# A change to a kernel

A Trainium2 kernel in raw Bass. Each change is traced through the code before it is run; then its result is given, and at the end why.

## The inputs

From the reference program:

~~~python
D_MODEL = 1024
BATCH = 1
SEQ = 256
DEPTH = 1
N_META = 16
D_SSM = D_MODEL // 2
SSM_GROUP = 16
N_SSM_GROUPS = D_SSM // SSM_GROUP
SSM_STATE = 64
D_CONV = D_MODEL // 2
CONV_WIDTH = 31
N_EXPERTS = 32
TOP_K = 4
D_EXPERT = D_MODEL
SWIGLU_LIMIT = 7.0
SWIGLU_ALPHA = 1.702
RMS_EPS = 1e-6
LN_EPS = 1e-5
DT_MIN = 1e-3
DT_MAX = 1e-1
D_IN_PROJ = D_SSM + 2 * D_CONV + 2 * D_MODEL
kernel_name = "hybrid_s5_conformer_moe_block"
~~~

The reference program's inputs, by name, type and shape:

~~~text
x: float32 [1, 256, 1024]
meta_tokens: float32 [16, 1024]
norm_mix_g: float32 [1, 1024]
w_in: float32 [1, 1024, 3584]
ssm_a_re: float32 [1, 32, 64]
ssm_a_im: float32 [1, 32, 64]
ssm_log_dt: float32 [1, 32]
ssm_b_re: float32 [1, 32, 64, 16]
ssm_b_im: float32 [1, 32, 64, 16]
ssm_c_re: float32 [1, 32, 16, 64]
ssm_c_im: float32 [1, 32, 16, 64]
ssm_d: float32 [1, 512]
w_s5_lin: float32 [1, 512, 1024]
w_s5_gate: float32 [1, 512, 1024]
conv_dw_w: float32 [1, 31, 1, 512]
conv_dw_b: float32 [1, 512]
conv_ln_g: float32 [1, 512]
conv_ln_b: float32 [1, 512]
w_conv_out: float32 [1, 512, 1024]
w_out: float32 [1, 1024, 1024]
norm_ffn_g: float32 [1, 1024]
router_w: float32 [1, 1024, 32]
router_b: float32 [1, 32]
w_gate_up: float32 [1, 32, 1024, 2048]
b_gate_up: float32 [1, 32, 2048]
w_down: float32 [1, 32, 1024, 1024]
b_down: float32 [1, 32, 1024]
norm_final_g: float32 [1024]
~~~

## The kernel

This version passes the check below. Parts that the changes do not touch are left out, as marked.

~~~python
from contextlib import ExitStack
import numpy as np
import concourse.bass as bass
from concourse import mybir
F32 = mybir.dt.float32
BF16 = mybir.dt.bfloat16
I32 = mybir.dt.int32
ALU = mybir.AluOpType
ACT = mybir.ActivationFunctionType
AX_X = mybir.AxisListType.X
P = 128
D = 1024
KT = D // P
S = 256
ST = S // P
META = 16
L = S + META
DS = D // 2
MT = DS // P
PM = MT - 1
NB = 16
QB = NB // MT
TAPS = 31
HALO = TAPS - 1 - META
EXP = 32
TOPK = 4
BS = 64
NBLK = EXP + (S * TOPK) // BS - 1
NBC = NBLK + 1
PAIR = 2
NPAIR = KT // PAIR
AHEAD = 2
TURNS = 5
EPS_RMS, EPS_LN = 1e-6, 1e-5
LIMIT, ALPHA = 7.0, 1.702
SLOT = 2048
NSLOT = 12
MSLOT = 7
NCK = L // 2
MC = META // 2
SC = S // 2
NPH = 26
SH = 4
TG = (TAPS + SH - 1) // SH
CW = HALO + L + 2
XW = S + SH * (TG - 1)
MAGIC = 1.5 * 2.0 ** 23
TWO_PI = (6.28125, 0.0019350051879882812, 3.0199159819567e-07)
LN2 = (0.693359375, -2.12194440e-4)
BIG = 9999.0
def build(nc, T, out):
    with ExitStack() as ctx:
        def sb(name, shape, dt=F32):
            return ctx.enter_context(nc.sbuf_tensor(name, shape, dt))
        def sem(name):
            return ctx.enter_context(nc.semaphore(name))
        Y_AT = NSLOT * SLOT
        G_AT = Y_AT + MT * S
        B_AT = G_AT + QB * L
        A_AT = B_AT + KT * L
# ... lines 61 to 65 left out
        early = sb("early", [P, 2048 + 2 * QB * L])
# ... lines 67 to 70 left out
        rW = sb("rW", [P, 1024])
        def view(r, at, *dims, rows=P, dt=F32):
            n = 1
            for d in dims:
# ... lines 75 to 130 left out
        h2 = view(rX, 0, ST, D)
# ... lines 132 to 138 left out
        hf = view(late, 0, ST, D)
# ... lines 140 to 143 left out
        hp = view(rC, 0, 3, ST, D, dt=BF16)
# ... lines 145 to 176 left out
        nbb = view(rC, 3072 + 512, P, rows=EXP)
        ident = sb("ident", [P, P])
        ones = sb("ones", [P, P])
        invc = sb("invc", [P, P])
# ... lines 181 to 206 left out
        ps = ctx.enter_context(nc.psum_tensor("ps", [P, 8, 512], F32))
# ... lines 208 to 217 left out
        h_tr, h_raw, gmix_in, gmix_tr = sem("h_tr"), sem("h_raw"), sem("gmix_in"), sem("gmix_tr")
        h_scaled, u_scaled, gmix_cols = sem("h_scaled"), sem("u_scaled"), sem("gmix_cols")
        par_tr, par_cols, disc_rows = sem("par_tr"), sem("par_cols"), sem("disc_rows")
        disc_tr, phases, sines, etab = sem("disc_tr"), sem("phases"), sem("sines"), sem("etab")
        bc_ready, bc_tr, bc_cols = sem("bc_ready"), sem("bc_tr"), sem("bc_cols")
        k_mm, drive_mm, drive_sb, drive_used = sem("k_mm"), sem("drive_mm"), sem("drive_sb"), sem("drive_used")
        kf_ready, states, y_mm, ya_ready = sem("kf_ready"), sem("states"), sem("y_mm"), sem("ya_ready")
        mm, mm_act, mm_dve, wo_used = sem("mm"), sem("mm_act"), sem("mm_dve"), sem("wo_used")
        glu, mean_mm, centred, squared, var_mm = (sem("glu"), sem("mean_mm"), sem("centred"), sem("squared"),
                                                  sem("var_mm"))
        var_ready, ln_root, ln_ready, conv_act = sem("var_ready"), sem("ln_root"), sem("ln_ready"), sem("conv_act")
        merge_ready, h2_ready, hf_ready = sem("merge_ready"), sem("h2_ready"), sem("hf_ready")
        h2T_act, h2T_dve, part1, rest1, part2, parts = (sem("h2T_act"), sem("h2T_dve"), sem("part1"), sem("rest1"),
                                                        sem("part2"), sem("parts"))
        logit_mm, top1, exps, masks, count_mm, pos_ready = (sem("logit_mm"), sem("top1"), sem("exps"), sem("masks"),
                                                            sem("count_mm"), sem("pos_ready"))
        plan_tr, plan_cols, plan_mm, plan_sel, plan = (sem("plan_tr"), sem("plan_cols"), sem("plan_mm"),
                                                       sem("plan_sel"), sem("plan"))
        onehot_ready, gather_mm, xT_ready = sem("onehot_ready"), sem("gather_mm"), sem("xT_ready")
        gu_done, dn_done, g1_ready, sg_ready, act_ready = (sem("gu_done"), sem("dn_done"), sem("g1_ready"),
                                                           sem("sg_ready"), sem("act_ready"))
        wsel_ready, act_tr, sel_tr, actT_ready, selT_ready = (sem("wsel_ready"), sem("act_tr"), sem("sel_tr"),
                                                              sem("actT_ready"), sem("selT_ready"))
        y_ready, scattered, blk_step, l1_ready = sem("y_ready"), sem("scattered"), sem("blk_step"), sem("l1_ready")
        stored, bq_zero, bgu_in, rw_in, bias_parts = (sem("stored"), sem("bq_zero"), sem("bgu_in"), sem("rw_in"),
# ... lines 243 to 262 left out
        N_IN, N_LOADS = len(in_cols), len(loads)
        PE_ORDER = []
# ... lines 265 to 269 left out
        def slot(n, dims):
            return view(ring, (n % MSLOT) * SLOT, *dims)
        USES = ["act"] * (2 * N_IN) + ["dve"] * (2 * KT)
        S5_USE, CO_USE = 2 * N_IN, 2 * N_IN + KT
        BANK = [4, 5, 6, 7, 0, 1]
        def bank(use):
            return BANK[(use - S5_USE) % 6]
        def emptied(eng, use):
            who = USES[use]
            eng.wait_ge(mm_act if who == "act" else mm_dve, USES[:use + 1].count(who))
        def used_up(eng, n):
            if n < N_IN:
                eng.wait_ge(mm, 2 * n + 2)
            elif n < N_IN + 4:
                eng.wait_ge(mm, S5_USE + 4 * ((n - N_IN) // 2 + 1))
            else:
                eng.wait_ge(mm, CO_USE + 4 * (n - N_IN - 3))
        gsl = [[view(ring, n * PAIR * SLOT, PAIR * SLOT) for n in range(NPAIR)] for odd in range(2)]
        gsl[1][0], gsl[1][1] = view(late, 0, PAIR * SLOT), view(early, 0, PAIR * SLOT)
        DN_AT, DN_ODD = KT * SLOT, KT * 1024
        dsl = [[view(ring, DN_AT + odd * DN_ODD + h * 4096, 4096) for h in range(2)] for odd in range(2)]
        def gu_rows(e, n):
            rows = T["w_gate_up"][0, e].rearrange("o (p k) n -> p (o k) n", k=KT)
            return rows[:, PAIR * n:PAIR * n + PAIR, :].rearrange("p k n -> p (k n)")
        def dn_rows(e, h):
            rows = T["w_down"][0, e].rearrange("o (h p j) n -> p (o h) (j n)", h=2, j=4)
            return rows[:, h, :]
        block = ctx.enter_context(nc.Block())
        @block.sync
        def _(sp):
            sp.dma_start(xin[0:P, 0, :], T["x"][0, 0:P, :]).then_inc(x_in[0], 16)
            sp.dma_start(xin[0:P, 1, :], T["x"][0, P:S, :]).then_inc(x_in[1], 16)
            def load(n):
                if n >= MSLOT:
                    used_up(sp, n - MSLOT)
                dims = (KT, 256) if n < N_IN else (MT, 512)
                sp.dma_start(slot(n, dims), loads[n]).then_inc(slot_in[n % MSLOT], 16)
            def whole(tail):
                sp.nop().then_inc(tail, 16)
            def first_gu(e, n):
                sp.dma_start(gsl[e][n], gu_rows(slice(e, e + 1), n)).then_inc(gu_in[e][n], 16)
            def first_dn(e, h):
                sp.dma_start(dsl[e][h], dn_rows(slice(e, e + 1), h)).then_inc(dn_in[e][h], 16)
            for n in range(2):
                load(n)
# ... lines 315 to 319 left out
            for name, at, n in (("ssm_d", 8, 4), ("conv_dw_b", 12, 4), ("conv_ln_g", 16, 4), ("conv_ln_b", 20, 4),
                                ("norm_ffn_g", 24, 8)):
                sp.dma_start(rows1[at:at + n, :], T[name].rearrange("o (m p) -> (o m) p", p=P)).then_inc(rows_in, 16)
            for n in range(2, 4):
                load(n)
# ... lines 325 to 338 left out
            sp.dma_start(taps, T["conv_dw_w"][0].rearrange("j o c -> (j o) c")[:, PM * P:].rearrange("j p -> p j"),
                         allow_slow_non_contiguous=True).then_inc(taps_in, 16)
            for n in range(N_IN, N_IN + 3):
                load(n)
            sp.wait_ge(drive_mm, MT)
            sp.dma_start(h2[:, 0, :], T["x"][0, 0:P, :]).then_inc(xres_in, 16)
            sp.dma_start(h2[:, 1, :], T["x"][0, P:S, :]).then_inc(xres_in, 16)
            for n in range(N_IN + 3, N_IN + 5):
                load(n)
            def load_wo(n):
                sp.dma_start(wo[n], wout[:, 2 * n:2 * n + 2, :]).then_inc(wo_in[n], 16)
# ... lines 350 to 362 left out
            for n in range(1, 4):
                load_wo(n)
            first_gu(0, 3)
            whole(gu_tail)
            used_up(sp, N_IN + 1)
            first_gu(0, 0)
            sp.wait_ge(ln_ready, 1)
            sp.dma_start(gffn, T["norm_ffn_g"][0:1, :].to_broadcast([P, D])).then_inc(late_in, 16)
            used_up(sp, N_IN + 3)
            first_gu(0, 1)
            used_up(sp, N_IN + 5)
            first_gu(0, 2)
            sp.wait_ge(wo_used, 2)
            first_dn(1, 0)
            sp.wait_ge(y_ready, 1)
            for h in range(2):
                sp.dma_start(ysb[64 * h:64 * h + EXP, :], T["b_down"][0, :, 512 * h:512 * h + 512]).then_inc(bdown_in, 16)
            sp.wait_ge(wo_mm, 2 * ST)
            first_dn(1, 1)
            whole(dn_tail)
            sp.wait_ge(parts, 2 * ST)
            first_gu(1, 0)
            sp.wait_ge(count_mm, 1)
            first_gu(1, 1)
            sp.wait_ge(plan, 1)
            def used_by(e):
                return sp.value_load(blk_last[0:1, bass.ds(e, 1)], min_val=0, max_val=NBLK - 1)
            def load_gu(e, odd, first, until, last):
                for n in range(first, until):
                    sp.wait_ge(gu_done, last * KT + PAIR * (n + 1))
                    sp.dma_start(gsl[odd][n], gu_rows(bass.ds(e, 1), n)).then_inc(gu_in[odd][n], 16)
                if until == NPAIR:
                    whole(gu_tail)
            def load_dn(e, odd, last):
                for h in range(2):
                    sp.wait_ge(dn_done, last * KT + 4 * (h + 1))
                    sp.dma_start(dsl[odd][h], dn_rows(bass.ds(e, 1), h)).then_inc(dn_in[odd][h], 16)
                whole(dn_tail)
            def load_last(last, before):
                e, odd = EXP - 1, (EXP - 1) % 2
                load_gu(e, odd, AHEAD, NPAIR - 1, last)
                sp.wait_ge(gu_done, last * KT + KT)
                rows = gu_rows(slice(e, e + 1), NPAIR - 1)
                sp.dma_start(gsl[odd][NPAIR - 1][:, 0:SLOT], rows[:, 0:SLOT]).then_inc(gu_in[odd][NPAIR - 1], 16)
                sp.dma_start(gsl[odd][NPAIR - 1][:, SLOT:], rows[:, SLOT:]).then_inc(gu_tail, 16)
                sp.wait_ge(dn_done, before * KT + 4)
                sp.dma_start(dsl[odd][0], dn_rows(slice(e, e + 1), 0)).then_inc(dn_in[odd][0], 16)
                sp.wait_ge(dn_done, before * KT + KT)
                rows = dn_rows(slice(e, e + 1), 1)
                sp.dma_start(dsl[odd][1][:, 0:SLOT], rows[:, 0:SLOT]).then_inc(dn_in[odd][1], 16)
                sp.dma_start(dsl[odd][1][:, SLOT:], rows[:, SLOT:]).then_inc(dn_tail, 16)
# ... lines 414 to 418 left out
            def in_step(e, odd):
                load_dn(e + 1, 1 - odd, used_by(e - 1))
                last = used_by(e)
                load_gu(e + 1, 1 - odd, AHEAD, NPAIR, last)
                load_gu(e + 2, odd, 0, AHEAD, last)
# ... lines 424 to 439 left out
            for c in range(ST):
                sp.wait_ge(result[c], 1)
                sp.dma_start(out[0, c * P:(c + 1) * P, :], h2[:, c, :]).then_inc(stored, 16)
            sp.wait_ge(stored, 16 * ST)
        @block.gpsimd
        def _(pool):
            n = [0]
            def link(ins):
                n[0] += 1
                ins.then_inc(pool_step, 1)
                pool.wait_ge(pool_step, n[0])
            link(nc.gpsimd.memset(ident[:, :], 0.0))
            nc.gpsimd.affine_select(out=ident[:, :], in_=ident[:, :], compare_op=ALU.not_equal, fill=1.0, base=0,
                                    pattern=[[-1, P]], channel_multiplier=1).then_inc(consts, 1)
            nc.gpsimd.memset(ones[:, :], 1.0).then_inc(consts, 1)
            nc.gpsimd.memset(invc[:, :], 1.0 / DS).then_inc(consts, 1)
            nc.gpsimd.iota(pidx[:, :], pattern=[[0, 1]], base=0, channel_multiplier=1,
                           allow_small_or_imprecise_dtypes=True).then_inc(consts, 1)
            nc.gpsimd.iota(expo[:, :], pattern=[[1, 17]], base=0, channel_multiplier=0,
                           allow_small_or_imprecise_dtypes=True).then_inc(consts, 1)
            link(nc.gpsimd.memset(seg[:, :], 1.0))
            link(nc.gpsimd.affine_select(out=seg[:, :], in_=seg[:, :], compare_op=ALU.is_ge, fill=0.0, base=0,
                                         pattern=[[-16, 8]], channel_multiplier=1))
            nc.gpsimd.affine_select(out=seg[:, :], in_=seg[:, :], compare_op=ALU.is_ge, fill=0.0, base=15,
                                    pattern=[[16, 8]], channel_multiplier=-1).then_inc(consts, 1)
            nc.gpsimd.memset(cin[:, :, 0:HALO], 0.0)
            nc.gpsimd.memset(cin[:, :, HALO + L:CW], 0.0).then_inc(consts, 1)
            pool.wait_ge(h_tr, KT)
            pool.wait_ge(sumsq, 1)
            pool.wait_ge(disc_rows, 1)
            pool.wait_ge(h_scaled, KT)
            nc.gpsimd.memset(bq, 0.0).then_inc(bq_zero, 1)
            def tap_matrices(m):
                nc.gpsimd.tensor_tensor(wtap, sel32[:, :].unsqueeze(1).unsqueeze(1).to_broadcast([P, TG, MT, 32]),
                                        cw[:, :, MT * m:MT * m + MT].unsqueeze(3).to_broadcast([P, TG, MT, 32]),
                                        ALU.mult).then_inc(taps_ready, 1)
            pool.wait_ge(cw_ready, 1)
            tap_matrices(0)
            pool.wait_ge(mm_act, 12)
            nc.gpsimd.tensor_tensor(cin[:, :, HALO:HALO + L], cin[:, :, HALO:HALO + L], cgate, ALU.mult
                                    ).then_inc(glu, 1)
            for m in range(1, PM):
                pool.wait_ge(conv_mm, m)
                tap_matrices(m)
            pool.wait_ge(shifts, 16 * MT * SH)
            pool.wait_ge(conv_dve, 1)
            link(nc.gpsimd.memset(upper, 1.0))
            nc.gpsimd.affine_select(out=upper, in_=upper, compare_op=ALU.is_gt, fill=0.0, base=0,
                                    pattern=[[1, P]], channel_multiplier=-1).then_inc(late_consts, 1)
            nc.gpsimd.memset(onesb, 1.0).then_inc(late_consts, 1)
            nc.gpsimd.iota(slots, pattern=[[0, 2], [1, BS]], base=0, channel_multiplier=0,
                           allow_small_or_imprecise_dtypes=True).then_inc(late_consts, 1)
            nc.gpsimd.iota(blks, pattern=[[1, NBC]], base=0, channel_multiplier=0,
                           allow_small_or_imprecise_dtypes=True).then_inc(late_consts, 1)
            link(nc.gpsimd.memset(tri, 1.0))
            nc.gpsimd.affine_select(out=tri, in_=tri, compare_op=ALU.is_ge, fill=0.0, base=0,
                                    pattern=[[1, EXP]], channel_multiplier=-1).then_inc(late_consts, 1)
            pool.wait_ge(ln_ready, 1)
            nc.gpsimd.memset(ebias, 0.0).then_inc(late_consts, 1)
            pool.wait_ge(merge_ready, KT)
            nc.gpsimd.memset(selT, 0.0).then_inc(late_consts, 1)
            pool.wait_ge(bias_parts, 1)
            nc.gpsimd.memset(ysb, 0.0).then_inc(y_ready, 1)
            for c in range(ST):
                for a in range(2):
                    pool.wait_ge(part1, 2 * c + a + 1)
                    at = slice(512 * a, 512 * a + 512)
                    nc.gpsimd.tensor_tensor(hf[:, c, at], hf[:, c, at], hp[:, 0, c, at], ALU.subtract).then_inc(rest1, 1)
                for a in range(2):
                    pool.wait_ge(part2, 2 * c + a + 1)
                    at = slice(512 * a, 512 * a + 512)
                    nc.gpsimd.tensor_tensor(hp[:, 2, c, at], hf[:, c, at], hp[:, 1, c, at], ALU.subtract).then_inc(parts, 1)
        @block.scalar
        def _(act):
            n = [0]
            def link(ins):
                n[0] += 1
                ins.then_inc(act_step, 1)
                act.wait_ge(act_step, n[0])
            act.dma_start(xin[0:META, 2, :], T["meta_tokens"]).then_inc(x_in[2], 16)
            act.dma_start(rows1[0:8, :], T["norm_mix_g"].rearrange("o (m p) -> (o m) p", p=P)).then_inc(gmix_in, 16)
            act.dma_start(ldt, T["ssm_log_dt"].rearrange("o (b g) -> (o b) g", g=2)).then_inc(par_in, 16)
            act.dma_start(arow[:, 2, :], T["ssm_a_re"].rearrange("o (b g) p -> (o b) (g p)", g=2)).then_inc(par_in, 16)
            act.dma_start(arow[:, 3, :], T["ssm_a_im"].rearrange("o (b g) p -> (o b) (g p)", g=2)).then_inc(par_in, 16)
# ... lines 524 to 533 left out
            def empty_z(z):
# ... lines 535 to 539 left out
                elif z < 12:
                    m = 2 * ((z - 4) // 4) + z % 2
                    if (z - 4) % 4 < 2:
                        ins = nc.scalar.copy(cin[:, m, HALO:HALO + L], ps[:, b, 0:L])
                    else:
                        ins = nc.scalar.activation(cgate[:, m, :], ps[:, b, 0:L], ACT.Sigmoid)
                else:
                    ins = nc.scalar.activation(gates[:, z - 12, :], ps[:, b, 0:S], ACT.Sigmoid)
                ins.then_inc(mm_act, 1)
            def empty_drive(m):
                act.wait_ge(drive_mm, m + 1)
                if m >= 2:
                    act.wait_ge(drive_used, m - 1)
                nc.scalar.copy(drive[m % 2].rearrange("p r j n -> p j r n"),
                               ps[:, 4:8, 0:L].rearrange("p j (r n) -> p j r n", n=NCK)).then_inc(drive_sb, 1)
            def gelu(m):
                act.wait_ge(y_mm, m + 1)
                nc.scalar.activation(ya[:, m, :].rearrange("p (n t) -> p t n", t=2),
                                     ps[:, 2 + 2 * (m // 2), (m % 2) * S:(m % 2) * S + S].rearrange(
                                         "p (t n) -> p t n", n=SC), ACT.Gelu).then_inc(ya_ready, 1)
            def sine_tables():
                act.wait_ge(phases, 1)
                nc.scalar.activation(es[:, :, :], phase, ACT.Sin).then_inc(sines, 1)
                nc.scalar.activation(ec[:, :, :], phase, ACT.Sin, scale=0.5).then_inc(sines, 1)
            def empty_bc():
                act.wait_ge(bc_tr, 24)
                for r in range(2):
                    nc.scalar.copy(bT[:, 2 * r:2 * r + 2, :, :].rearrange("p a m c -> p (a m c)"),
                                   ps[:, 4 + 2 * r:6 + 2 * r, :].rearrange("p a c -> p (a c)")).then_inc(bc_cols, 1)
                nc.scalar.copy(cT.rearrange("p r b c -> p (r b c)"), ps[:, 2:4, :].rearrange("p a c -> p (a c)")
                               ).then_inc(bc_cols, 1)
# ... lines 571 to 588 left out
            def s5_gate(k):
                act.wait_ge(mm, S5_USE + k + 1)
                if k >= 2:
                    act.wait_ge(merge_ready, k - 1)
                nc.scalar.activation(sig[:, k % 2, :], ps[:, bank(S5_USE + k), S:2 * S], ACT.Sigmoid
                                     ).then_inc(gated, 1)
# ... lines 595 to 608 left out
            for c in range(ST):
                act.wait_ge(h2_tr, 2 * c + 1)
                nc.scalar.copy(h2T[:, 0:4, c * P:(c + 1) * P], ps[:, 2 * c, :].rearrange("p (k t) -> p k t", t=P)
                               ).then_inc(h2T_act, 1)
                act.wait_ge(h2_ready, 2 * c + 2)
                nc.scalar.activation(squares, h2[:, c, :], ACT.Square, accum_out=ss[:, c:c + 1]).then_inc(sumsq, 1)
                act.wait_ge(ms_ready, 2 + c)
                nc.scalar.activation(ss[:, 9 + c:10 + c], ss[:, 6 + c:7 + c], ACT.Sqrt).then_inc(root, 1)
                for a in range(2):
                    act.wait_ge(hf_ready, 2 * c + a + 1)
                    nc.scalar.copy(hp[:, 0, c, 512 * a:512 * a + 512], hf[:, c, 512 * a:512 * a + 512]).then_inc(part1, 1)
                for a in range(2):
                    act.wait_ge(rest1, 2 * c + a + 1)
                    nc.scalar.copy(hp[:, 1, c, 512 * a:512 * a + 512], hf[:, c, 512 * a:512 * a + 512]).then_inc(part2, 1)
                act.wait_ge(top1, c + 1)
                nc.scalar.activation(ex[:, c, :], lg[:, c, :], ACT.Exp, bias=rs1[:, c:c + 1]).then_inc(exps, 1)
                if c == 0:
                    link(nc.scalar.activation(ss[:, 15:16], ss[:, 14:15], ACT.Sqrt))
            act.wait_ge(gather_mm, 1)
            nc.scalar.copy(xT, ps[:, 3, :].rearrange("p (k s) -> p k s", s=BS)).then_inc(xT_ready, 1)
            act.wait_ge(plan, 1)
            total = act.value_load(blk_until[0:1, EXP - 1:EXP], min_val=EXP, max_val=NBLK)
            nc.scalar.copy(ss[:, 15:16], ss[:, 14:15]).then_inc(table, 1)
            def one_block(i):
                act.wait_ge(table, 2 * i + 1)
# ... lines 634 to 658 left out
            act.wait_ge(final_scale, 1)
            nc.scalar.activation(h2[:, 0, :], scaled[:, 0, :], ACT.Copy, scale=ss[:, 12:13]).then_inc(result[0], 1)
        @block.vector
        def _(dve):
            n = [0]
            def link(ins):
                n[0] += 1
                ins.then_inc(dve_step, 1)
                dve.wait_ge(dve_step, n[0])
            def rsqrt(at, width):
                a, r, o, t = (ss[:, k + at:k + at + width] for k in (6, 9, 12, 9))
                link(nc.vector.reciprocal(o, r))
                link(nc.vector.tensor_tensor(t, a, o, ALU.mult))
                link(nc.vector.tensor_tensor(t, t, o, ALU.mult))
                link(nc.vector.tensor_scalar(t, t, -0.5, 1.5, ALU.mult, ALU.add))
                link(nc.vector.tensor_tensor(o, o, t, ALU.mult))
# ... lines 675 to 692 left out
            def wrap(x, k):
                link(nc.vector.tensor_scalar(k, x, 1.0 / (2 * np.pi), MAGIC, ALU.mult, ALU.add))
                link(nc.vector.tensor_scalar(k, k, -MAGIC, None, ALU.add))
                for c in TWO_PI:
                    link(nc.vector.scalar_tensor_tensor(x, k, -c, x, ALU.mult, ALU.add))
                link(nc.vector.tensor_scalar(x, x, -3.1415925, 3.1415925, ALU.max, ALU.min))
# ... lines 699 to 737 left out
            TT = nc.vector.tensor_tensor
# ... lines 739 to 809 left out
                def e1(t):
                    return t[:, bs, 0:17].unsqueeze(3).to_broadcast([P, 8, 17, 8])
                def e2(t):
                    return t[:, bs, 17:25].unsqueeze(2).to_broadcast([P, 8, 17, 8])
                def grid(t):
                    return t.rearrange("p j (a b) -> p j a b", b=8)
# ... lines 816 to 870 left out
            link(TT(cptmp, crb, aib, ALU.mult))
            TT(cp[:, 1, :, :, :], cp[:, 1, :, :, :], cptmp, ALU.subtract).then_inc(cp_ready, 1)
            recurrence(1)
            tables(1)
# ... lines 875 to 897 left out
            def s5_merge(n):
                use = S5_USE + n
                dve.wait_ge(gated, n + 1)
                dve.wait_ge(mm, use + 1)
                link(TT(mtmp, ps[:, bank(use), 0:S], sig[:, n % 2, :], ALU.mult))
                nc.vector.engine_nop().then_inc(mm_dve, 1)
                TT(merged[:, n, :], mtmp, gates[:, n, :], ALU.mult).then_inc(merge_ready, 1)
                dve.wait_ge(merge_ready, n + 1)
# ... lines 906 to 915 left out
            link(nc.vector.tensor_copy(bp, bgu))
            link(TT(bgu, bgu, bp, ALU.subtract))
            link(nc.vector.tensor_copy(bg2, bgu))
            link(TT(bgu, bgu, bg2, ALU.subtract))
            link(nc.vector.tensor_copy(bp[32:64, :], bg2[32:64, :]))
            link(nc.vector.tensor_copy(bp[64:96, :], bgu[64:96, :]))
# ... lines 922 to 928 left out
            def second_norm(c):
                for h in range(2):
                    dve.wait_ge(wo_mm, 2 * c + h + 1)
                    part = h2[:, c, 512 * h:512 * h + 512]
                    TT(part, part, ps[:, 4 + 2 * c + h, :], ALU.add).then_inc(h2_ready, 1)
                dve.wait_ge(h2_ready, 2 * c + 2)
# ... lines 935 to 937 left out
                dve.wait_ge(sumsq, 2 + c)
                nc.vector.tensor_scalar(ss[:, 6 + c:7 + c], ss[:, c:c + 1], 1.0 / D, EPS_RMS, ALU.mult, ALU.add
                                        ).then_inc(ms_ready, 1)
                dve.wait_ge(root, 2 + c)
                rsqrt(c, 1)
                for a in range(2):
                    ks = slice(4 * a, 4 * a + 4)
                    nc.vector.scalar_tensor_tensor(hf[:, c, :].rearrange("t (k p) -> t k p", p=P)[:, ks, :],
                                                   h2[:, c, :].rearrange("t (p k) -> t k p", k=KT)[:, ks, :],
                                                   ss[:, 12 + c:13 + c],
                                                   gffn.rearrange("t (p k) -> t k p", k=KT)[:, ks, :], ALU.mult, ALU.mult
                                                   ).then_inc(hf_ready, 1)
            def choose(c):
                dve.wait_ge(logit_mm, c + 1)
                link(nc.vector.scalar_tensor_tensor(lg[:, c, :], ps[:, 2 * c, 0:EXP], ss[:, 12 + c:13 + c], rb,
                                                    ALU.mult, ALU.add))
                link(nc.vector.max(v8[:, c, :], lg[:, c, :]))
                nc.vector.tensor_scalar(rs1[:, c:c + 1], v8[:, c, 0:1], -1.0, None, ALU.mult).then_inc(top1, 1)
                v4 = v8[:, c, TOPK - 1:TOPK].to_broadcast([P, EXP])
                TT(eq[:, c, :], lg[:, c, :], v4, ALU.is_equal)
                link(TT(gt[:, c, :], lg[:, c, :], v4, ALU.is_gt))
                nc.vector.tensor_reduce(rs1[:, 2 + c:3 + c], gt[:, c, :], AX_X, ALU.add)
                link(nc.vector.tensor_tensor_scan(ce[:, c, :], ones[:, 0:EXP], eq[:, c, :], 0.0, ALU.mult, ALU.add))
                link(nc.vector.tensor_scalar(rs1[:, 4 + c:5 + c], rs1[:, 2 + c:3 + c], -1.0, float(TOPK), ALU.mult,
                                             ALU.add))
                link(nc.vector.scalar_tensor_tensor(ce[:, c, :], ce[:, c, :], rs1[:, 4 + c:5 + c], eq[:, c, :],
                                                    ALU.is_le, ALU.mult))
                link(TT(mask[:, c, :], gt[:, c, :], ce[:, c, :], ALU.add))
                nc.vector.tensor_copy(maskb[:, c, :], mask[:, c, :]).then_inc(masks, 1)
                link(nc.vector.tensor_scalar(posm[:, c, :], mask[:, c, :], -BIG, BIG, ALU.mult, ALU.add))
            def weigh(c):
                dve.wait_ge(exps, c + 1)
                link(TT(ex[:, c, :], ex[:, c, :], mask[:, c, :], ALU.mult))
                link(nc.vector.tensor_reduce(rs1[:, 6 + c:7 + c], ex[:, c, :], AX_X, ALU.add))
                link(nc.vector.reciprocal(rs1[:, 8 + c:9 + c], rs1[:, 6 + c:7 + c]))
                link(nc.vector.tensor_scalar(comb[:, c, :], ex[:, c, :], rs1[:, 8 + c:9 + c], None, ALU.mult))
            def ebias_for(i):
                return nc.vector.tensor_copy(ebias[:, 0, 0:BS], bk[:, bass.ds(i, 1)].to_broadcast([P, BS]))
            def onehot_for():
                for c in range(ST):
                    ins = nc.vector.tensor_scalar(onehot[:, c, :], slots[:, 0, :], cur[:, c:c + 1], None, ALU.is_equal)
                return ins
            link(nc.vector.tensor_scalar(bk[:, 0:1], pmod[:, :], 0.0, None, ALU.is_equal))
            ebias_for(0)
            second_norm(0)
            choose(0)
            weigh(0)
            second_norm(1)
            choose(1)
            dve.wait_ge(count_mm, 1)
            cnt, nb = rs1[0:EXP, 13:14], rs1[0:EXP, 11:12]
            nc.vector.tensor_copy(cnt, ps[0:EXP, 1, 96:97])
            link(TT(posm, posm, ps[:, 1, 0:ST * EXP].rearrange("p (c e) -> p c e", e=EXP), ALU.add))
            link(nc.vector.tensor_copy(cur[:, 0:2], posm[:, :, 0]))
            onehot_for().then_inc(onehot_ready, 1)
            link(nc.vector.tensor_scalar(nb, cnt, float(BS), 1.0, ALU.is_gt, ALU.add))
            for b in range(2, S // BS):
                link(nc.vector.scalar_tensor_tensor(nb, cnt, float(BS * b), nb, ALU.is_gt, ALU.add))
            nc.vector.engine_nop().then_inc(blocks_ready, 1)
            dve.wait_ge(plan_tr, 1)
            link(nc.vector.tensor_copy(rs1[0:EXP, 12:13], ps[0:EXP, 2, 32:33]))
            nc.vector.tensor_scalar(nbb, ones[0:EXP, :], nb, None, ALU.mult)
            nc.vector.tensor_copy(blk_until[:, :], ps[0:1, 2, 64:64 + EXP])
            nc.vector.tensor_scalar(blk_last[:, :], ps[0:1, 2, 64:64 + EXP], -1.0, None, ALU.add)
            link(nc.vector.tensor_scalar(cmp, blks[0:EXP, :], rs1[0:EXP, 12:13], None, ALU.is_ge))
            nc.vector.engine_nop().then_inc(plan_cols, 1)
            dve.wait_ge(plan_mm, 1)
            link(nc.vector.tensor_copy(blk_expert[:, :], ps[0:1, 2, 128:128 + NBC]))
            link(nc.vector.tensor_scalar(blk_odd[:, :], blk_expert[:, :], 1, None, ALU.bitwise_and))
            nc.vector.engine_nop().then_inc(plan, 1)
            link(nc.vector.tensor_scalar(bk, ps[:, 2, 128:128 + NBC], pmod[:, :], None, ALU.is_equal))
            link(TT(off, blks, ps[:, 2, 192:192 + NBC], ALU.subtract))
            link(nc.vector.tensor_scalar(off, off, float(BS), None, ALU.mult))
            weigh(1)
# ... lines 1012 to 1018 left out
            sel = ps[:, 2, 0:4 * NBC].rearrange("p (a b) -> p a b", b=NBC)
            link(TT(blkcol[:, 0:2, :], sel[:, 0:2, :], off.unsqueeze(1).to_broadcast([P, 2, NBC]), ALU.subtract))
            link(nc.vector.tensor_copy(blkcol[:, 2:4, :], sel[:, 2:4, :]))
            nc.vector.engine_nop().then_inc(blk_step, 1)
# ... lines 1023 to 1062 left out
            nc.vector.scalar_tensor_tensor(h2[:, 1, 512:], ps[:, 7, :], ss[:, 13:14], gfin[:, 512:], ALU.mult, ALU.mult)
            nc.vector.tensor_scalar(h2[:, 1, 0:512], scaled[:, 1, 0:512], ss[:, 13:14], None, ALU.mult).then_inc(result[1], 1)
        @block.tensor
        def _(pe):
            pe.wait_ge(consts, 7)
            pe.wait_ge(gmix_in, 16)
            nc.tensor.transpose(ps[:, 7, L:L + 8], rows1[0:8, :], ident[0:8, 0:8]).then_inc(gmix_tr, 1)
            for c, rows, at in ((2, META, 0), (0, P, META), (1, P, META + P)):
                pe.wait_ge(x_in[c], 16)
# ... lines 1072 to 1078 left out
            def row_scales():
                pe.wait_ge(scales, 3)
                for c, rows, b, at in ((2, META, 4, 0), (0, P, 4, META), (1, P, 5, 0)):
                    ins = nc.tensor.matmul(ps[:, b, L + at:L + at + rows], ones[0:rows, :], diag[0:rows, c, 0:rows],
                                           start=True, stop=True)
                ins.then_inc(rbc_mm, 1)
            def discretised():
                pe.wait_ge(disc_rows, 1)
                for c in range(4):
                    ins = nc.tensor.transpose(ps[:, 6, L + NB * c:L + NB * c + NB], arow[:, c, :], ident[0:NB, 0:NB])
                ins.then_inc(disc_tr, 1)
# ... lines 1090 to 1106 left out
            def parameters():
                pe.wait_ge(rows_in, 16 * 5)
                pe.wait_ge(tap_in, 16 * (TG + 1))
                nc.tensor.transpose(ps[:, 2, 128:160], rows1, ident[0:32, 0:32]).then_inc(par_tr, 1)
                nc.tensor.transpose(ps[:, 2, 0:P], rows2, ident[:, :]).then_inc(par_tr, 1)
            def transposed_bc():
                pe.wait_ge(bc_ready, 8)
                pe.wait_ge(cw_ready, 1)
                for a in range(4):
                    for m in range(MT):
                        nc.tensor.transpose(ps[:, 4 + a, m * P:(m + 1) * P],
                                            bq[:, a, m * QB:(m + 1) * QB, :, :].rearrange("p j g h -> p (j g h)"),
                                            ident[:, :]).then_inc(bc_tr, 1)
                for ri in range(2):
                    for m in range(MT):
# ... lines 1122 to 1124 left out
            def kernels():
                pe.wait_ge(bc_cols, 3)
                for m in range(MT):
                    for lag in range(2):
                        at = (2 * (m % 2) + lag) * P
                        for ri in range(2):
                            ins = nc.tensor.matmul(
                                ps[:, 2 + m // 2, at:at + P],
                                bq[:, 2 * ri + 1 - lag, m * QB:(m + 1) * QB, :, :].rearrange("p j g h -> p (j g h)"),
                                cT[:, ri, m * QB:(m + 1) * QB, :].rearrange("p j c -> p (j c)"), start=(ri == 0),
                                stop=(ri == 1))
                ins.then_inc(k_mm, 1)
# ... lines 1137 to 1181 left out
            def mean():
                pe.wait_ge(conv_sb, PM)
                pe.wait_ge(conv_dve, 1)
                for m in range(MT):
                    ins = nc.tensor.matmul(ps[:, 3, 0:S], invc[:, :], cacc[:, m, :], start=(m == 0), stop=(m == MT - 1))
                ins.then_inc(mean_mm, 1)
            def variance():
                pe.wait_ge(squared, 1)
                for m in range(MT):
                    ins = nc.tensor.matmul(ps[:, 3, S:2 * S], invc[:, :], csq[:, m, :], start=(m == 0),
                                           stop=(m == MT - 1))
                ins.then_inc(var_mm, 1)
# ... lines 1194 to 1243 left out
            def residual_cols(c):
                for h in range(2):
                    pe.wait_ge(h2_ready, 2 * c + h + 1)
                    if c == 0:
                        pe.wait_ge(merge_ready, 2 * KT)
                    for k in range(4 * h, 4 * h + 4):
                        ins = nc.tensor.transpose(ps[:, 2 * c + h, (k % 4) * P:(k % 4) * P + P],
                                                  h2[:, c, k * P:(k + 1) * P], ident[:, :])
                    ins.then_inc(h2_tr, 1)
            def logits(c):
                pe.wait_ge(h2T_act, c + 1)
                pe.wait_ge(h2T_dve, c + 1)
                pe.wait_ge(rw_ready, 1)
                for k in range(KT):
                    ins = nc.tensor.matmul(ps[:, 2 * c, 0:EXP], h2T[:, k, c * P:(c + 1) * P], rw[:, k, :],
                                           start=(k == 0), stop=(k == KT - 1))
                ins.then_inc(logit_mm, 1)
# ... lines 1261 to 1271 left out
                                               w[:, k % 2, 512 * h:512 * h + 512], start=(k == 0), stop=(k == KT - 1))
                        if k == KT - 1:
                            ins.then_inc(wo_mm, 1)
                    if c == 1:
                        if k % 2 and k < KT - 1:
                            ins.then_inc(wo_used, 1)
                        if k == 1:
                            residual_cols(0)
                        if k == 3:
                            logits(0)
            residual_cols(1)
            logits(1)
            def residual(c):
                for h in range(2):
                    nc.tensor.matmul(ps[:, 4 + 2 * c + h, :], ident[:, :], h2[:, c, 512 * h:512 * h + 512], start=True,
                                     stop=False, skip_group_check=True)
            def gather(first, until):
                for k in range(first, until):
                    for c in range(ST):
                        for part in range(3):
                            ins = nc.tensor.matmul(ps[:, 3, k * BS:(k + 1) * BS], hp[:, part, c, k * P:(k + 1) * P],
                                                   onehot[:, c, :], start=(c == 0 and part == 0),
                                                   stop=(c == 1 and part == 2))
                return ins
            def scatter(last=False):
                for c in range(ST):
                    for h in range(2):
                        ins = nc.tensor.matmul(ps[:, 4 + 2 * c + h, :], selT[64 * h:64 * h + 64, c * P:(c + 1) * P],
                                               ysb[64 * h:64 * h + 64, :], start=False, stop=False,
                                               skip_group_check=True, tile_position=(64 * h, 0))
                        if last:
                            ins.then_inc(scattered, 1)
            def gate_up(e, odd, first, until):
                for k in range(PAIR * first, PAIR * until):
                    n = k // PAIR
                    if k % PAIR == 0:
                        if n < AHEAD:
                            pe.wait_ge(gu_in[odd][n], e * 8 + 16 - 8 * odd)
                        else:
                            pe.wait_ge(gu_in[0][n], e * 16 + 16)
                    elif n == NPAIR - 1:
                        pe.wait_ge(gu_tail, e * 16 + 16)
                    for a in range(2):
                        for h in range(2):
                            at = (k % PAIR) * SLOT + a * D + 512 * h
                            ins = nc.tensor.matmul(ps[64 * h:64 * h + 64, a, :], xT[:, k, :], gsl[odd][n][:, at:at + 512],
                                                   start=False, stop=(k == KT - 1), skip_group_check=True,
                                                   tile_position=(0, 64 * h))
                    ins.then_inc(gu_done, 1)
            def down(e, odd):
                for k in range(KT):
                    if k % 4 == 0:
                        pe.wait_ge(dn_in[odd][k // 4], e * 8 + 16 - 8 * odd)
                    elif k == 6:
                        pe.wait_ge(dn_tail, e * 16 + 16)
                    for h in range(2):
                        at = (k % 4) * 1024 + 512 * h
                        ins = nc.tensor.matmul(ps[64 * h:64 * h + 64, 2, :],
                                               actT[:, k % 4, 64 * (k // 4):64 * (k // 4) + 64],
                                               dsl[odd][k // 4][:, at:at + 512], start=(k == 0), stop=(k == KT - 1),
                                               skip_group_check=True, tile_position=(0, 64 * h))
                    ins.then_inc(dn_done, 1)
            def bias():
                for a in range(2):
                    for h in range(2):
                        nc.tensor.matmul(ps[64 * h:64 * h + 64, a, :], ebias[0:96, 0, 0:BS],
                                         bp[:, a * D + 512 * h:a * D + 512 * h + 512], start=True, stop=False,
                                         skip_group_check=True, tile_position=(0, 64 * h))
            def middle(i):
                pe.wait_ge(y_ready, i + 1)
# ... lines 1342 to 1345 left out
                for j in range(4):
                    ins = nc.tensor.transpose(ps[:, 0, j * P:(j + 1) * P], l1.rearrange("p (n j) -> p j n", j=4)[:, j, :],
                                              ident[:, :])
                ins.then_inc(act_tr, 1)
                pe.wait_ge(wsel_ready, i + 1)
                for c in range(ST):
                    ins = nc.tensor.transpose(ps[:, 1, c * P:(c + 1) * P], wsel[:, c, :], ident[:, :])
                ins.then_inc(sel_tr, 1)
                gather(2, KT).then_inc(gather_mm, 1)
# ... lines 1355 to 1359 left out
                bias()
                pe.wait_ge(xT_ready, i + 1)
                with pe.If(odd < 1):
                    gate_up(e, 0, 0, AHEAD)
                with pe.If(odd > 0):
                    gate_up(e, 1, 0, AHEAD)
                gate_up(e, 0, AHEAD, NPAIR)
                middle(i)
                with pe.If(odd < 1):
                    down(e, 0)
                with pe.If(odd > 0):
                    down(e, 1)
            residual(0)
            residual(1)
            pe.wait_ge(late_consts, 7)
            pe.wait_ge(masks, 2)
            nc.tensor.matmul(ps[:, 1, 0:EXP], upper, maskb[:, 0, :], start=True, stop=True)
            nc.tensor.matmul(ps[:, 1, EXP:2 * EXP], onesb, maskb[:, 0, :], start=True, stop=False)
            nc.tensor.matmul(ps[:, 1, EXP:2 * EXP], upper, maskb[:, 1, :], start=False, stop=True)
            for c in range(ST):
                ins = nc.tensor.matmul(ps[0:EXP, 1, 96:97], maskb[:, c, :], onesb[:, 0:1], start=(c == 0), stop=(c == 1))
            ins.then_inc(count_mm, 1)
            pe.wait_ge(onehot_ready, 1)
            bias()
            pe.wait_ge(parts, 2 * ST - 1)
            gather(0, KT // 2)
            pe.wait_ge(parts, 2 * ST)
            gather(KT // 2, KT).then_inc(gather_mm, 1)
            pe.wait_ge(blocks_ready, 1)
            nb = rs1[0:EXP, 11:12]
            nc.tensor.matmul(ps[0:EXP, 2, 32:33], tri, nb, start=True, stop=True)
            nc.tensor.matmul(ps[0:1, 2, 64:64 + EXP], nb, tri, start=True, stop=True).then_inc(plan_tr, 1)
            pe.wait_ge(xT_ready, 1)
            gate_up(0, 0, 0, 1)
            pe.wait_ge(plan_cols, 1)
            nc.tensor.matmul(ps[:, 2, 128:128 + NBC], ones[0:EXP, :], cmp, start=True, stop=True)
            nc.tensor.matmul(ps[:, 2, 192:192 + NBC], nbb, cmp, start=True, stop=True).then_inc(plan_mm, 1)
            gate_up(0, 0, 1, 2)
            pe.wait_ge(pos_ready, 1)
            for a, t in enumerate((posm, comb)):
                for c in range(ST):
                    ins = nc.tensor.transpose(ps[0:EXP, 2, (2 * a + c) * P:(2 * a + c + 1) * P], t[:, c, :], ident[:, :])
            ins.then_inc(pc_tr, 1)
            gate_up(0, 0, 2, 3)
            pe.wait_ge(selT_ready, 1)
            for a in range(4):
                ins = nc.tensor.matmul(ps[:, 2, a * NBC:(a + 1) * NBC], pcT[:, a, :], bk[0:EXP, :], start=True, stop=True)
            ins.then_inc(plan_sel, 1)
            gate_up(0, 0, 3, NPAIR)
# ... lines 1409 to 1421 left out
            pe.wait_ge(selT_ready, total + 1)
            scatter(last=True)
_INS = ["x", "meta_tokens", "norm_mix_g", "w_in", "ssm_a_re", "ssm_a_im", "ssm_log_dt", "ssm_b_re", "ssm_b_im",
        "ssm_c_re", "ssm_c_im", "ssm_d", "w_s5_lin", "w_s5_gate", "conv_dw_w", "conv_dw_b", "conv_ln_g", "conv_ln_b",
        "w_conv_out", "w_out", "norm_ffn_g", "router_w", "router_b", "w_gate_up", "b_gate_up", "w_down", "b_down",
        "norm_final_g"]
def kernel(**inputs):
    import concourse.bacc as bacc
    from concourse.bass_utils import run_bass_kernel_spmd as run
    nc = bacc.Bacc("TRN2", target_bir_lowering=False, num_devices=1)
    arrays, aps = {}, {}
    for name in _INS:
        a = np.ascontiguousarray(inputs[name])
        arrays[f"in_{name}"] = a
        aps[name] = nc.dram_tensor(f"in_{name}", a.shape, mybir.dt.from_np(a.dtype), kind="ExternalInput").ap()
    out = nc.dram_tensor("out", (1, S, D), F32, kind="ExternalOutput").ap()
    build(nc, aps, out)
    r = run(nc, [arrays], core_ids=[0])
    return r.results[0]["out"]
~~~

## The check

Each version is built for the chip and then run in the instruction-level simulator with its race detector on. The run must end, and the outputs must be finite and agree with the reference within bounds. A version can fail by a data race, a semaphore race, a deadlock, NaN or inf, wrong values, a read of memory that it has not written, or a refusal by the build. The simulator fills memory that was never written with NaN and refuses most reads of bytes that still belong to an earlier tile.

## Change 1, to the kernel above

~~~diff
--- before.py
+++ after.py
@@ -227,6 +227,7 @@
                                                   sem("var_mm"))
         var_ready, ln_root, ln_ready, conv_act = sem("var_ready"), sem("ln_root"), sem("ln_ready"), sem("conv_act")
         merge_ready, h2_ready, hf_ready = sem("merge_ready"), sem("h2_ready"), sem("hf_ready")
+        rest_dve, parts_dve, kept = sem("rest_dve"), sem("parts_dve"), sem("kept")
         h2T_act, h2T_dve, part1, rest1, part2, parts = (sem("h2T_act"), sem("h2T_dve"), sem("part1"), sem("rest1"),
                                                         sem("part2"), sem("parts"))
         logit_mm, top1, exps, masks, count_mm, pos_ready = (sem("logit_mm"), sem("top1"), sem("exps"), sem("masks"),
@@ -380,10 +381,11 @@
             sp.wait_ge(wo_mm, 2 * ST)
             first_dn(1, 1)
             whole(dn_tail)
-            sp.wait_ge(parts, 2 * ST)
+            sp.wait_ge(kept, 1)
+            first_gu(1, 1)
+            sp.wait_ge(parts, 2)
+            sp.wait_ge(parts_dve, 2)
             first_gu(1, 0)
-            sp.wait_ge(count_mm, 1)
-            first_gu(1, 1)
             sp.wait_ge(plan, 1)
             def used_by(e):
                 return sp.value_load(blk_last[0:1, bass.ds(e, 1)], min_val=0, max_val=NBLK - 1)
@@ -500,15 +502,14 @@
             nc.gpsimd.memset(selT, 0.0).then_inc(late_consts, 1)
             pool.wait_ge(bias_parts, 1)
             nc.gpsimd.memset(ysb, 0.0).then_inc(y_ready, 1)
-            for c in range(ST):
-                for a in range(2):
-                    pool.wait_ge(part1, 2 * c + a + 1)
-                    at = slice(512 * a, 512 * a + 512)
-                    nc.gpsimd.tensor_tensor(hf[:, c, at], hf[:, c, at], hp[:, 0, c, at], ALU.subtract).then_inc(rest1, 1)
-                for a in range(2):
-                    pool.wait_ge(part2, 2 * c + a + 1)
-                    at = slice(512 * a, 512 * a + 512)
-                    nc.gpsimd.tensor_tensor(hp[:, 2, c, at], hf[:, c, at], hp[:, 1, c, at], ALU.subtract).then_inc(parts, 1)
+            for a in range(2):
+                pool.wait_ge(part1, a + 1)
+                at = slice(512 * a, 512 * a + 512)
+                nc.gpsimd.tensor_tensor(hf[:, 0, at], hf[:, 0, at], hp[:, 0, 0, at], ALU.subtract).then_inc(rest1, 1)
+            for a in range(2):
+                pool.wait_ge(part2, a + 1)
+                at = slice(512 * a, 512 * a + 512)
+                nc.gpsimd.tensor_tensor(hp[:, 2, 0, at], hf[:, 0, at], hp[:, 1, 0, at], ALU.subtract).then_inc(parts, 1)
         @block.scalar
         def _(act):
             n = [0]
@@ -618,7 +619,10 @@
                     act.wait_ge(hf_ready, 2 * c + a + 1)
                     nc.scalar.copy(hp[:, 0, c, 512 * a:512 * a + 512], hf[:, c, 512 * a:512 * a + 512]).then_inc(part1, 1)
                 for a in range(2):
-                    act.wait_ge(rest1, 2 * c + a + 1)
+                    if c == 0:
+                        act.wait_ge(rest1, a + 1)
+                    else:
+                        act.wait_ge(rest_dve, a + 1)
                     nc.scalar.copy(hp[:, 1, c, 512 * a:512 * a + 512], hf[:, c, 512 * a:512 * a + 512]).then_inc(part2, 1)
                 act.wait_ge(top1, c + 1)
                 nc.scalar.activation(ex[:, c, :], lg[:, c, :], ACT.Exp, bias=rs1[:, c:c + 1]).then_inc(exps, 1)
@@ -947,6 +951,16 @@
                                                    ss[:, 12 + c:13 + c],
                                                    gffn.rearrange("t (p k) -> t k p", k=KT)[:, ks, :], ALU.mult, ALU.mult
                                                    ).then_inc(hf_ready, 1)
+            def first_rest():
+                for a in range(2):
+                    dve.wait_ge(part1, 2 + a + 1)
+                    at = slice(512 * a, 512 * a + 512)
+                    TT(hf[:, 1, at], hf[:, 1, at], hp[:, 0, 1, at], ALU.subtract).then_inc(rest_dve, 1)
+            def last_part():
+                for a in range(2):
+                    dve.wait_ge(part2, 2 + a + 1)
+                    at = slice(512 * a, 512 * a + 512)
+                    TT(hp[:, 2, 1, at], hf[:, 1, at], hp[:, 1, 1, at], ALU.subtract).then_inc(parts_dve, 1)
             def choose(c):
                 dve.wait_ge(logit_mm, c + 1)
                 link(nc.vector.scalar_tensor_tensor(lg[:, c, :], ps[:, 2 * c, 0:EXP], ss[:, 12 + c:13 + c], rb,
@@ -964,6 +978,8 @@
                                                     ALU.is_le, ALU.mult))
                 link(TT(mask[:, c, :], gt[:, c, :], ce[:, c, :], ALU.add))
                 nc.vector.tensor_copy(maskb[:, c, :], mask[:, c, :]).then_inc(masks, 1)
+                if c == 1:
+                    first_rest()
                 link(nc.vector.tensor_scalar(posm[:, c, :], mask[:, c, :], -BIG, BIG, ALU.mult, ALU.add))
             def weigh(c):
                 dve.wait_ge(exps, c + 1)
@@ -990,6 +1006,7 @@
             link(TT(posm, posm, ps[:, 1, 0:ST * EXP].rearrange("p (c e) -> p c e", e=EXP), ALU.add))
             link(nc.vector.tensor_copy(cur[:, 0:2], posm[:, :, 0]))
             onehot_for().then_inc(onehot_ready, 1)
+            last_part()
             link(nc.vector.tensor_scalar(nb, cnt, float(BS), 1.0, ALU.is_gt, ALU.add))
             for b in range(2, S // BS):
                 link(nc.vector.scalar_tensor_tensor(nb, cnt, float(BS * b), nb, ALU.is_gt, ALU.add))
@@ -1281,10 +1298,11 @@
                             logits(0)
             residual_cols(1)
             logits(1)
-            def residual(c):
-                for h in range(2):
-                    nc.tensor.matmul(ps[:, 4 + 2 * c + h, :], ident[:, :], h2[:, c, 512 * h:512 * h + 512], start=True,
-                                     stop=False, skip_group_check=True)
+            def residual(c, first, until):
+                for h in range(first, until):
+                    ins = nc.tensor.matmul(ps[:, 4 + 2 * c + h, :], ident[:, :], h2[:, c, 512 * h:512 * h + 512], start=True,
+                                           stop=False, skip_group_check=True)
+                return ins
             def gather(first, until):
                 for k in range(first, until):
                     for c in range(ST):
@@ -1369,8 +1387,8 @@
                     down(e, 0)
                 with pe.If(odd > 0):
                     down(e, 1)
-            residual(0)
-            residual(1)
+            residual(0, 0, 2)
+            residual(1, 0, 1)
             pe.wait_ge(late_consts, 7)
             pe.wait_ge(masks, 2)
             nc.tensor.matmul(ps[:, 1, 0:EXP], upper, maskb[:, 0, :], start=True, stop=True)
@@ -1379,11 +1397,13 @@
             for c in range(ST):
                 ins = nc.tensor.matmul(ps[0:EXP, 1, 96:97], maskb[:, c, :], onesb[:, 0:1], start=(c == 0), stop=(c == 1))
             ins.then_inc(count_mm, 1)
+            residual(1, 1, 2).then_inc(kept, 1)
             pe.wait_ge(onehot_ready, 1)
             bias()
-            pe.wait_ge(parts, 2 * ST - 1)
+            pe.wait_ge(parts, 2)
+            pe.wait_ge(parts_dve, 1)
             gather(0, KT // 2)
-            pe.wait_ge(parts, 2 * ST)
+            pe.wait_ge(parts_dve, 2)
             gather(KT // 2, KT).then_inc(gather_mm, 1)
             pe.wait_ge(blocks_ready, 1)
             nb = rs1[0:EXP, 11:12]
~~~

### Trace

1. Hunks in order.
 - Three semaphores are added: `rest_dve`, `parts_dve`, `kept`.
 - Sync queue: the load into `gsl[1][1]` (`early`, 4096 columns) now waits `kept` ≥ 1 and precedes the load into `gsl[1][0]` (`late`), which waits `parts` ≥ 2 and `parts_dve` ≥ 2.
 - Pool: the split is kept for c = 0 only (`hf[:, 0]`, `hp[:, 2, 0]`).
 - Scalar: at c = 1 the second copy waits `rest_dve`.
 - Vector: `first_rest` and `last_part` are defined. The first is called in `choose(1)` after `masks`, the second after `onehot_ready`.
 - Tensor: `residual` takes a range of h. The bank 7 matmul moves behind `count_mm` and increments `kept`. The gather waits change.

2. Is each half of c = 1 ordered?
 - Scalar copies `hp[:, 0, 1, 0:512]` after `hf_ready` ≥ 3 and raises `part1` to 3.
 - `first_rest`, a = 0, waits `dve.wait_ge(part1, 2 + a + 1)`, that is 3, then rewrites `hf[:, 1, 0:512]`, raising `rest_dve` to 1. For a = 1 the values are 4 and 2.
 - Scalar waits `rest_dve` 1 and 2, copies `hp[:, 1, 1, at]`, and raises `part2` to 3 and 4.
 - `last_part` waits 3 and 4, writes `hp[:, 2, 1, at]`, and raises `parts_dve` to 1 and 2.

 The Vector page of the Trainium skill warns that same-engine read-after-write is not safe by program order. Here `last_part` reads `hf` written by `first_rest`, but the path from `rest_dve` through the scalar copy to `part2` lies between them. The first read of `hf` in `first_rest` likewise follows `hf_ready`, which increments on completion and is met by scalar before `part1`. Both reads are closed by semaphores.

3. Is c = 0 intact? Pool waits `part1` 1, 2 and `part2` 1, 2. Scalar at c = 0 waits `rest1` 1, 2. Pool raises `parts` to 2 and then ends. The printed waits on `parts` above 2 are gone from both the sync and the tensor queue. Whether an unprinted line waits on it cannot be seen.

4. Can the waits form a cycle?
 - Vector order is second_norm(0), choose(0), weigh(0), second_norm(1), choose(1). `weigh(0)` needs `exps` 1, which scalar gives after `rest1` 2 and `top1` 1. Pool supplies the former and choose(0) the latter.
 - Scalar at c = 1 gives `part1` 3 and 4 before it asks for `rest_dve`. What it needs for `part1` (`h2_tr`, `h2_ready`, `ms_ready`, `hf_ready`) comes from work before `choose(1)`.
 - `choose(1)` needs `logit_mm` 2. The tensor queue waits there for `h2T_act` 2, given at the head of scalar's c = 1 pass, and for `h2T_dve` 2, whose increment is unprinted. `first_rest` sits behind `masks`, so it does not hold back the count matmuls.
 - `last_part` sits behind `count_mm`, and the `part2` values it needs ask only for `rest_dve`, already raised. `top1` 2 was raised in `choose(1)`, so scalar goes on to `exps`.
 - The tensor queue then waits `onehot_ready`, raised before `last_part`; `parts` 2; `parts_dve` 1 and 2; and then `blocks_ready`, raised after it.

 No edge points backwards.

5. Do the gathers read finished data? `gather(0, KT // 2)` covers k = 0..3, columns 0 to 511. For c = 0 it has `parts` 2, all three parts in full. For c = 1 it has `parts_dve` 1, which follows `part2` 3 and `part1` 3: all three parts of columns 0 to 511. k = 4..7 follow `parts_dve` 2. The old threshold 3 on one counter becomes 2 plus 1 on two counters, each raised by one engine, so no mixed increments can meet a wait.

6. Does the early load overwrite live bytes? `kept` sits on a matmul after the count matmul in the same queue. The Trainium skill's TensorE page says matmuls start and complete in program order, so `kept` implies `count_mm` and everything the old wait on it covered. What was lost is the preceding `parts` ≥ 4. The accesses that it alone covered are the c = 1 split: `hf`, a view of `late`, and `hp`, a view of `rC`. The load goes to `early`. All Vector work through `masks` 2 is still implied, including the norm and the logits.

7. Does the `late` load overwrite `hf`? Its readers are Pool at c = 0 (`parts` 2), Vector at c = 1 (`parts_dve` 2), and scalar, whose `part2` copies both waiters have observed. The tensor queue reads `hp`, not `hf`. All readers are covered.

8. Can the sync queue starve someone? Before `kept` the tensor queue needs `late_consts` 7 and `masks` 2, and neither rests on a load issued after that wait. The loads into `gsl[1][*]` raise `gu_in[1][0]` and `gu_in[1][1]`, one each, so swapping their order changes no count. The first expert runs with odd = 0, whose loads were issued before.

9. Is the moved residual matmul safe? `residual(1, 1, 2)` writes bank 4 + 2 + 1 = 7 with `start=True`. Vector's read of bank 7 in `second_norm(1)` is finished: `residual_cols(1)` waited `h2_ready` 4. Meanwhile Vector reads bank 1, a different bank. Every scatter comes later in the queue, so the accumulation still finds its seed.

10. Does the later read of `h2[:, 1, 512:]` meet a writer? That read now runs beside Vector's work after `count_mm`: `cnt`, `posm`, `cur`, `onehot`. `h2` occupies `rX` columns 0 to 2047, the read being columns 1536 to 2047. `posm` was already written before `count_mm`. Where `onehot` and `cur` lie is in left-out lines; an overlap would be a race, but no printed line shows one. The sync load, the visible overwriter, waits `kept`. The printed writes to `h2` itself come at the end of the kernel, long after.

11. Are the operands legal? `TT` takes float32 `hf` and bfloat16 `hp` in SBUF, both starting at partition 0, so the two-quadrant hang does not apply. Only SBUF is written, so PSUM's 4-byte write rule is not involved. The arithmetic is the same subtraction in fp32. No buffer grows.

12. Neighbours: in `choose(1)` the linked write of `posm` follows `first_rest` and touches other data. After `last_part`, `nb` reads `cnt`, which linked instructions already separate from its write.

13. Weighing: no printed line yields a fault. The riskiest new access is the read of `h2[:, 1, 512:]` behind `count_mm`; against the load it is closed by `sp.wait_ge(kept, 1)`, and against Vector it rests on an unseen placement. The next riskiest is the split of c = 1, closed by `dve.wait_ge(part1, 2 + a + 1)`, `act.wait_ge(rest_dve, a + 1)` and `dve.wait_ge(part2, 2 + a + 1)`. The forecast is a pass, with a data race as the remaining danger.

Verdict before the run: it passes the check (chance of passing: 80 in 100).

### Result

The version passed the check.

## Why change 1 passed

A near version failed with a data race:

~~~text
RaceCondition: Single-core race (core 0)
WRITE(early) without proper synchronization with prior op READ(early) which is PE instruction #707, but this WRITE is only synchronized with PE instructions through #706. The current op is SDMA packets on HWDGE queue of SP (qSPDynamicHW) engines 0,1,2,3,4,5,6,7,8,9,10,11,12,13,14,15 (#80 on engine 0).
Prior Instruction I-2948 :  PE Matmult out=[dt.float32@ps_set+3584:[[4096, 128], [1, 512]]] in=[dt.float32@early_set+1536:[[4224, 128], [1, 512]], dt.float32@ident_set:[[128, 128], [1, 128]]] start_tensor_calc=True stop_tensor_calc=False tile_size=(128, 128) tile_position=(0, 0) 
[cut]
~~~

From that version to this one:

~~~diff
--- before.py
+++ after.py
@@ -228,5 +228,5 @@
         var_ready, ln_root, ln_ready, conv_act = sem("var_ready"), sem("ln_root"), sem("ln_ready"), sem("conv_act")
         merge_ready, h2_ready, hf_ready = sem("merge_ready"), sem("h2_ready"), sem("hf_ready")
-        rest_dve, parts_dve = sem("rest_dve"), sem("parts_dve")
+        rest_dve, parts_dve, kept = sem("rest_dve"), sem("parts_dve"), sem("kept")
         h2T_act, h2T_dve, part1, rest1, part2, parts = (sem("h2T_act"), sem("h2T_dve"), sem("part1"), sem("rest1"),
                                                         sem("part2"), sem("parts"))
@@ -382,9 +382,9 @@
             first_dn(1, 1)
             whole(dn_tail)
+            sp.wait_ge(kept, 1)
+            first_gu(1, 1)
             sp.wait_ge(parts, 2)
             sp.wait_ge(parts_dve, 2)
             first_gu(1, 0)
-            sp.wait_ge(count_mm, 1)
-            first_gu(1, 1)
             sp.wait_ge(plan, 1)
             def used_by(e):
@@ -1301,6 +1301,7 @@
             def residual(c, first, until):
                 for h in range(first, until):
-                    nc.tensor.matmul(ps[:, 4 + 2 * c + h, :], ident[:, :], h2[:, c, 512 * h:512 * h + 512], start=True,
-                                     stop=False, skip_group_check=True)
+                    ins = nc.tensor.matmul(ps[:, 4 + 2 * c + h, :], ident[:, :], h2[:, c, 512 * h:512 * h + 512], start=True,
+                                           stop=False, skip_group_check=True)
+                return ins
             def gather(first, until):
                 for k in range(first, until):
@@ -1397,5 +1398,5 @@
                 ins = nc.tensor.matmul(ps[0:EXP, 1, 96:97], maskb[:, c, :], onesb[:, 0:1], start=(c == 0), stop=(c == 1))
             ins.then_inc(count_mm, 1)
-            residual(1, 1, 2)
+            residual(1, 1, 2).then_inc(kept, 1)
             pe.wait_ge(onehot_ready, 1)
             bias()
~~~

The riskiest point is the moved bank 7 matmul, which now runs after the increment of `count_mm` and reads `h2[:, 1, 512:]`. The message places that operand at `early_set+1536` and the output at `ps_set+3584`, which is 7 × 512, so bank 7. The load `first_gu(1, 1)` overwrites columns 0 to 4095 of `early`.

In the near version that load came after `sp.wait_ge(count_mm, 1)`, but `residual(1, 1, 2)` stood behind the increment. The message says the write was ordered only through PE #706, while the read is #707. #706 is likely the last count matmul. The near version's waits on `parts` and `parts_dve` say nothing about #707 either.

In the kernel before the change, `residual(1)` preceded the count matmuls in the queue, so `count_mm` covered its reads.

This version puts `.then_inc(kept, 1)` on the reading matmul itself and makes the load wait for it with `sp.wait_ge(kept, 1)`. The deciding rule comes from the message and the code: the overwriting load must wait until the last reading matmul has completed, which an increment on that matmul, on a later matmul or on a drain behind it shows. The Trainium skill adds that matmuls complete in program order, so `kept` covers the earlier `residual` reads too. The split of c = 1 is closed by `part1`, `rest_dve`, `part2` and `parts_dve`.

On a chip. No chip run of this version is shown, and a pass in the simulator leaves that open.

The trace in hindsight. The forecast was right. Step 10 decided it, with "waits `kept`", though that `rX` lies in `early` was in left-out lines.

Step 6 is false: "The accesses that it alone covered are the c = 1 split". Nothing printed orders Pool's c = 0 subtraction into `hp[:, 2, 0]` before `kept` either; it is harmless, since the load goes to `early`.

Step 10 is false: "`posm` was already written before `count_mm`". The c = 1 write follows `masks` 2 and `first_rest`, while of Vector's work in `choose(1)` `count_mm` needs only what comes up to `masks` 2, and `posm` is written again after that wait. Its "The printed writes to `h2` itself come at the end of the kernel" is false too: the sync loads that raise `xres_in` and the additions in `second_norm` also write `h2`. The additions are harmless, since `residual_cols(1)` waits for `h2_ready` 4 ahead of the moved matmul in the queue.

Step 7's "All readers are covered" and step 10's placement of `onehot` and `cur` rested on left-out lines. The pass settles both for the simulator.

To carry over. When a matmul that reads a buffer is moved behind the increment that released that buffer to a DMA load, check that the load now waits on an increment on the moved matmul itself, on a later matmul or on a drain behind it.
